# A change to a kernel

A Trainium2 kernel in Tile for eight cores. Each change is traced through the code before it is run; then its result is given, and at the end why.

## The inputs

From the reference program:

~~~python
D_MODEL = 2048
BATCH = 1
SEQ = 1024
DEPTH = 1
D_MIX = D_MODEL
SB_HEADS = 8
SB_HEAD_DIM = 128
SB_WIDTH = SB_HEADS * SB_HEAD_DIM
DF_HEADS = 8
DF_QK_DIM = 64
DF_V_DIM = 2 * DF_QK_DIM
DF_WIDTH = DF_HEADS * DF_V_DIM
ROPE_DIM = DF_QK_DIM // 4
ROPE_THETA = 500000.0
PLE_DIM = 256
Q_BLOCK = 128
NORM_EPS = 1e-6
SUBLN_EPS = 1e-5
LAMBDA_STD = 0.1
IN_SIZES = (SB_WIDTH, SB_WIDTH, SB_WIDTH, SB_WIDTH,
            DF_HEADS * 2 * DF_QK_DIM, DF_HEADS * 2 * DF_QK_DIM,
            DF_WIDTH, DF_WIDTH)
IN_COLS = sum(IN_SIZES)
kernel_name = "hybrid_stickbreak_diffattn_ple"
_drawn_inputs = setup_float32
def setup_float32(seed: int = 0) -> dict:
    key = jax.random.key(0)
    ks = jax.random.split(key, 16)
    f32 = jnp.float32
    nrm = lambda k, shape, scale: jax.random.normal(k, shape, f32) * scale
    return {
        "x": nrm(ks[0], (BATCH, SEQ, D_MODEL), 1.0),
        "p": nrm(ks[1], (DEPTH, BATCH, SEQ, PLE_DIM), 1.0),
        "norm_mix_g": 1.0 + nrm(ks[2], (DEPTH, D_MODEL), 0.02),
        "w_in": nrm(ks[3], (DEPTH, D_MODEL, IN_COLS), D_MODEL ** -0.5),
        "lambda_q1": nrm(ks[4], (DEPTH, DF_QK_DIM), LAMBDA_STD),
        "lambda_k1": nrm(ks[5], (DEPTH, DF_QK_DIM), LAMBDA_STD),
        "lambda_q2": nrm(ks[6], (DEPTH, DF_QK_DIM), LAMBDA_STD),
        "lambda_k2": nrm(ks[7], (DEPTH, DF_QK_DIM), LAMBDA_STD),
        "subln_g": 1.0 + nrm(ks[8], (DEPTH, DF_V_DIM), 0.02),
        "w_out": nrm(ks[9], (DEPTH, D_MIX, D_MODEL), D_MIX ** -0.5),
        "norm_ple_g": 1.0 + nrm(ks[10], (DEPTH, D_MODEL), 0.02),
        "w_ple_gate": nrm(ks[11], (DEPTH, D_MODEL, D_MODEL), D_MODEL ** -0.5),
        "w_ple_proj": nrm(ks[12], (DEPTH, PLE_DIM, D_MODEL), PLE_DIM ** -0.5),
        "norm_final_g": 1.0 + nrm(ks[13], (D_MODEL,), 0.02),
    }
def setup_float32(seed=0):
    import zlib
    import numpy as np
    out = dict(_drawn_inputs(seed))
    spreads = {}
    factors = {'norm_mix_g': 3.93,
     'lambda_k1': 6.312,
     'lambda_q2': 6.707,
     'subln_g': 69.371,
     'norm_ple_g': 200.0,
     'norm_final_g': 21.283,
     'p': 3.172,
     'w_ple_gate': 4.517,
     'w_ple_proj': 3.175}
    for name, (base, spread) in spreads.items():
        noise = np.random.default_rng([zlib.crc32(name.encode()), seed]).standard_normal(out[name].shape)
        drawn = base * np.exp(spread * noise) if base else spread * noise
        out[name] = __import__('jax').numpy.asarray(drawn.astype(out[name].dtype))
    for name, factor in factors.items():
        out[name] = (out[name] * factor).astype(out[name].dtype)
    return out
def setup_inputs():
    return {k: jnp.asarray(v).astype(jnp.bfloat16) for k, v in setup_float32(0).items()}
~~~

## The kernel

This version passes the check below. Parts that the changes do not touch are left out, as marked.

~~~python
import ml_dtypes
import numpy as np
import concourse.bass as bass
from concourse.libnrt import PhysicalAddress, get_dma_mask_from_physical, logical_to_physical_core_id
from concourse import mybir
F32 = mybir.dt.float32
BF16 = mybir.dt.bfloat16
F16 = mybir.dt.float16
AF = mybir.ActivationFunctionType
OP = mybir.AluOpType
AX = mybir.AxisListType
CORES = ("core_a", "core_b", "hbm")
S = 1024
D = 2048
NT = 8
KB = 16
# ... lines 17 to 22 left out
def _chip(arm):
# ... lines 24 to 27 left out
    free = {r: get_dma_mask_from_physical(arm.pa.phys, ph) for r, ph in enumerate(phys)}
# ... lines 29 to 33 left out
    for r in range(8):
        to.append((PhysicalAddress.from_phys(phys[r], node_id=node), masks[r]))
# ... lines 36 to 40 left out
def _rope_tables():
    inv = (500000.0 ** (-np.arange(0, 16, 2, dtype=np.float32) / 16.0)).astype(np.float32)
    ang = (np.arange(S, dtype=np.float32)[:, None] * inv[None, :]).astype(np.float32)
    c, s = np.cos(ang).T, np.sin(ang).T
    cos = np.ones((128, S), np.float32)
    sin = np.zeros((128, S), np.float32)
# ... lines 47 to 56 left out
def kernel(tc, ins, outs):
    nc = tc.nc
    x, p, w_in = ins["x"], ins["p"], ins["w_in"]
# ... lines 60 to 62 left out
    cos_d = nc.inline_tensor(cos_np, name="rope_cos")
    sin_d = nc.inline_tensor(sin_np, name="rope_sin")
# ... lines 65 to 67 left out
    tri_d = nc.inline_tensor(tri_np.astype(ml_dtypes.bfloat16), name="tri_tab")
    from contextlib import ExitStack
    with ExitStack() as st:
        big = st.enter_context(tc.tile_pool(name="big", bufs=1))
        con = st.enter_context(tc.tile_pool(name="con", bufs=1))
        tmp = st.enter_context(tc.tile_pool(name="tmp", bufs=2))
        sml = st.enter_context(tc.tile_pool(name="sml", bufs=4))
        psm = st.enter_context(tc.tile_pool(name="psm", bufs=2, space=bass.MemoryType.PSUM))
        K = 1024
        xT = [big.tile([128, S], BF16, name=f"xT{k}", tag=f"xT{k}", offset=k * 2 * K) for k in range(KB)]
        o = 32 * K
        wseg = {}
        for nm in ("sbk", "sbq", "dfk", "dfq", "sbg", "dfg"):
            wseg[nm] = big.tile([128, KB, 128], BF16, name="w" + nm, tag="w" + nm, offset=o)
            o += 4 * K
        wv = big.tile([128, KB, 256], BF16, name="wv", tag="wv", offset=o)
        o = 64 * K
        wo = [None] * KB
        for k in range(8):
            wo[k] = big.tile([128, D], BF16, name=f"wo{k}", tag=f"wo{k}", offset=o)
            o += 4 * K
        od = o
        xr = [big.tile([128, 2, S], BF16, name=f"xr{j}", tag=f"xr{j}", offset=od + (j % 4) * 4 * K) for j in range(8)]
        acc_a = big.tile([128, S], F32, name="acc_a", tag="acc_a", offset=od + 16 * K)
        acc_b = big.tile([128, S], F32, name="acc_b", tag="acc_b", offset=od + 20 * K)
        accb = big.tile([128, S], BF16, name="accb", tag="accb", offset=od + 24 * K)
        aoff = {}
        cur = 128 * K
        def at(nm, shape, dt, nbytes):
            nonlocal cur
            t = big.tile(shape, dt, name=nm, tag=nm, offset=cur)
            aoff[nm] = cur
            cur += nbytes
            return t
        def small(ap, shape, nm, dt=BF16, eng=None):
            t = con.tile(shape, dt, name=nm, tag=nm)
            (eng or nc.sync).dma_start(out=t[:], in_=ap)
            return t
        SEG = dict(sbq=0, sbk=1, sbv=2, sbg=3, dfq=4, dfk=5, dfv=6, dfg=7)
        w_r = w_in[0].rearrange("(kb p) n -> p kb n", p=128)
        def wsl(nm):
            return w_r[:, :, bass.ds(pid * 128 + SEG[nm] * 1024, 128)]
        gm_b = small(ins["norm_mix_g"][0].rearrange("(kb p) -> p kb", p=128), [128, KB], "gm_b", eng=nc.scalar)
        eye_f = small(eye_d[:, :], [128, 128], "eye_f", F32, nc.scalar)
        wst = []
        for j in range(8):
            if j % 2 == 0:
                for nm in ("sbk", "sbq"):
                    nc.sync.dma_start(out=wseg[nm][:, 2 * j:2 * j + 4, :], in_=wsl(nm)[:, 2 * j:2 * j + 4, :])
            nc.sync.dma_start_transpose(out=xr[j][:], in_=x[0, :, j * 256:(j + 1) * 256])
        nc.sync.dma_start(out=wv[:, :, 0:128], in_=wsl("sbv"))
        nc.sync.dma_start(out=wv[:, :, 128:256], in_=wsl("dfv"))
        for nm in ("dfk", "dfq"):
            nc.sync.dma_start(out=wseg[nm][:], in_=wsl(nm))
        cosT = big.tile([128, S], F32, name="cosT", tag="cosT", offset=od)
        sinT = big.tile([128, S], F32, name="sinT", tag="sinT", offset=od + 4 * K)
        wple = big.tile([128, 2, D], BF16, name="wple", tag="wple", offset=od + 24 * K)
        eye_b = con.tile([128, 128], BF16, name="eye_b")
        nc.vector.tensor_copy(eye_b[:], eye_f[:])
        gm = con.tile([128, KB], F32, name="gm")
        nc.vector.tensor_copy(gm[:], gm_b[:])
        ones = con.tile([128, 128], BF16, name="ones")
        nc.vector.memset(ones[:], 1.0)
        rstd = con.tile([128, NT], F32, name="rstd")
        qT = at("qT", [128, S], BF16, 2 * K)
        kT = at("kT", [128, S], BF16, 2 * K)
        sil_s = at("sil_s", [128, S], BF16, 2 * K)
        mix_s = at("mix_s", [128, S], BF16, 2 * K)
        rstd_bc = at("rstd_bc", [128, S], F32, 4 * K)
        qz = [at(f"qz{c}", [128, S], F16, 2 * K) for c in range(2)]
        kd = at("kd", [128, S], F16, 2 * K)
        sil_d = at("sil_d", [128, S], BF16, 2 * K)
        mix_d = at("mix_d", [128, S], BF16, 2 * K)
        v_sb = [at(f"v{t}", [128, 256], BF16, 512) for t in range(NT)]
        mhalf = con.tile([128, 1], F32, name="mhalf")
        nc.vector.memset(mhalf[:], -0.5)
        def rsqrt_pool(dst, ssum, n, eps):
            v = sml.tile([128, 1], F32, name="v", tag="v")
            nc.gpsimd.tensor_scalar(out=v[:], in0=ssum, scalar1=1.0 / n, scalar2=eps, op0=OP.mult, op1=OP.add)
            nc.gpsimd.tensor_tensor(out=dst, in0=v[:], in1=mhalf[:], op=OP.pow)
# ... lines 148 to 195 stand in the diff
            sg = tmp.tile([128, 512], F32, name="sg", tag="gs", bufs=3)
            nc.scalar.activation(sg[:], gs[:], AF.Tanh, scale=0.5)
            nc.gpsimd.tensor_scalar(out=gs[:], in0=gs[:], scalar1=0.5, scalar2=None, op0=OP.mult)
            nc.gpsimd.tensor_tensor(out=sg[:], in0=gs[:], in1=sg[:], op=OP.mult)
            nc.vector.tensor_tensor(out=dst[:, sl], in0=gs[:], in1=sg[:], op=OP.add)
        def proj_v(t):
            ps = psm.tile([128, 256], F32, name="pv", tag="p")
# ... lines 203 to 229 stand in the diff
                c1 = min(W, c0 + 512)
                nc.tensor.matmul(z[:, c0:c1], qT[:, i * 128:(i + 1) * 128], kT[:, c0:c1], start=True, stop=True)
            nb = tmp.tile([128, S], F32, name="nb", tag="f4")
            nc.scalar.activation(nb[:, 0:W], z[:, 0:W], AF.Tanh, scale=-0.5 * SB_SCALE)
            nc.vector.tensor_scalar(out=nb[:, 0:W], in0=nb[:, 0:W], scalar1=0.5, scalar2=0.5, op0=OP.mult, op1=OP.add)
            nc.gpsimd.affine_select(out=nb[:, i * 128:W], in_=nb[:, i * 128:W], pattern=[[-1, 128]],
                                    compare_op=OP.is_gt, fill=1.0, base=0, channel_multiplier=1)
            P = tmp.tile([128, S + 8], F32, name="P", tag="P")
# ... lines 238 to 258 stand in the diff
            nm = sml.tile([128, 2], F32, name="nm", tag="nm")
            for c in range(2):
                s = psm.tile([128, S], F32, name="s", tag="s")
                for c0 in range(0, W, 512):
                    c1 = min(W, c0 + 512)
                    last = c1 == W
# ... lines 265 to 283 stand in the diff
            ss = sml.tile([128, 1], F32, name="ss2", tag="ss")
            jk = tmp.tile([128, 128], F32, name="jk", tag="rb")
# ... lines 286 to 309 stand in the diff
        sub_b = small(ins["subln_g"][0].rearrange("(p o) -> p o", o=1), [128, 1], "sub_b")
        gsub = con.tile([128, 1], F32, name="gsub")
        nc.vector.tensor_scalar(out=gsub[:], in0=sub_b[:], scalar1=1.0 - LAMBDA_INIT, scalar2=None, op0=OP.mult)
        for nm in ("sbg", "dfg"):
# ... lines 314 to 326 stand in the diff
                    me, to = _chip(arm)
                    cc.remote_dma_fused([
                        bass.RemoteDMATransfer(
                            dma_engine_mask=mask, srcs=[src[:, r * 128:(r + 1) * 128]],
# ... lines 331 to 336 stand in the diff
        for c in range(2):
            nc.vector.scalar_tensor_tensor(out=jl[:], in0=lam_t[:, 2 * c, :], scalar=1.0, in1=lam_t[:, 2 * c + 1, :],
                                           op0=OP.mult, op1=OP.mult, accum_out=d12[:, c:c + 1])
# ... lines 340 to 396 stand in the diff
        for cb in range(4):
            cs = slice(cb * 512, (cb + 1) * 512)
            for k in range(8):
                nc.tensor.matmul(acc[cb], rec_d[:, k, :], wo[8 + k][:, cs], start=False, stop=(k == 7))
            nc.vector.tensor_tensor(out=hh[:, cs], in0=acc[cb], in1=xl[:, cs], op=OP.add)
            hg = tmp.tile([128, 512], BF16, name="hg", tag="q0")
            nc.vector.tensor_tensor(out=hg[:], in0=hh[:, cs], in1=gple[:, cs], op=OP.mult)
            jk = tmp.tile([128, 512], F32, name="jk2", tag="gs", bufs=3)
            nc.scalar.activation(jk[:], hh[:, cs], AF.Square, accum_out=ss4[:, cb:cb + 1])
            tp = psm.tile([128, 4, 128], BF16, name="htp", tag="t", bufs=1)
            for j in range(4):
                nc.tensor.transpose(tp[:, j, :], hg[:, j * 128:(j + 1) * 128], eye_b[:])
            nc.scalar.activation(hT[:, cb * 4:(cb + 1) * 4, :], tp[:], AF.Copy)
        sst = con.tile([128, 1], F32, name="sst")
        nc.vector.reduce_sum(out=sst[:], in_=ss4[:], axis=AX.X)
        rple = con.tile([128, 1], F32, name="rple")
        rsqrt_pool(rple[:], sst[:], D, 1e-6)
        nc.gpsimd.tensor_scalar(out=rple[:], in0=rple[:], scalar1=0.5, scalar2=None, op0=OP.mult)
        gfin = big.tile([128, D], BF16, name="gfin", tag="gfin", offset=od)
        nc.sync.dma_start(out=gfin[:], in_=ins["norm_final_g"][:].rearrange("(o d) -> o d", o=1).to_broadcast([128, D]))
        g01 = psm.tile([128, 2, 512], F32, name="g01", tag="s")
        g23 = psm.tile([128, 2, 512], F32, name="g23", tag="s")
        gac = [g01[:, 0, :], g01[:, 1, :], g23[:, 0, :], g23[:, 1, :]]
        h2g = big.tile([128, D], F32, name="h2g", tag="h2g", offset=aoff["rstd_bc"])
        st4 = con.tile([128, 4], F32, name="st4")
        for cb in range(4):
            for k in range(8):
                nc.tensor.matmul(gac[cb], hT[:, k, :], wg[k][:, cb * 512:(cb + 1) * 512], start=(k == 0), stop=False)
        for cb in range(4):
            cs = slice(cb * 512, (cb + 1) * 512)
            for k in range(8, KB):
                nc.tensor.matmul(gac[cb], hT[:, k, :], wg[k][:, cs], start=False, stop=(k == KB - 1))
            sg = tmp.tile([128, 512], F32, name="sg2", tag="gs", bufs=3)
            nc.scalar.activation(sg[:], gac[cb], AF.Tanh, scale=rple[:])
            nc.vector.scalar_tensor_tensor(out=sg[:], in0=sg[:], scalar=1.0, in1=ple[:, cs], op0=OP.add, op1=OP.mult)
            nc.vector.tensor_tensor(out=hh[:, cs], in0=hh[:, cs], in1=sg[:], op=OP.add)
            jk = tmp.tile([128, 512], F32, name="jk3", tag="gs", bufs=3)
            nc.scalar.activation(jk[:], hh[:, cs], AF.Square, accum_out=st4[:, cb:cb + 1])
            nc.gpsimd.tensor_tensor(out=h2g[:, cs], in0=hh[:, cs], in1=gfin[:, cs], op=OP.mult)
        stt = con.tile([128, 1], F32, name="stt")
        nc.vector.reduce_sum(out=stt[:], in_=st4[:], axis=AX.X)
        rfin = con.tile([128, 1], F32, name="rfin")
        rsqrt_pool(rfin[:], stt[:], D, 1e-6)
# ... lines 440 to 445 stand in the diff
                me = arm.logical % 8
                if me:
                    pa, mask = _to_first(arm)
                    cc.remote_dma(every[:, me, :], res[:], remote_sem=cc.sems[0], pid=pa.pnc, routing_id=pa.rid,
                                  dma_engine_mask=mask)
                else:
                    cc.wait_entry_barrier(synchronizes=[every[:]])
                    n = 0
                    for r in range(1, 8):
                        ph = logical_to_physical_core_id(arm.logical + r, arm.node_id_4, trn_type="TRN2")
                        n += bin(get_dma_mask_from_physical(ph, arm.pa.phys)).count("1")
                    nc.sync.dma_start(out=out[0, 0:128, :], in_=res[:])
                    cc.wait_inc(cc.sems[0], n, acquire=[every[:]])
                    for r in range(1, 8):
                        nc.sync.dma_start(out=out[0, r * 128:(r + 1) * 128, :], in_=every[:, r, :])
~~~

## The check

Each version is built for the chip and then run in the instruction-level simulator with its race detector on. The run must end, and the outputs must be finite and agree with the reference within bounds. A version can fail by a data race, a semaphore race, a deadlock, NaN or inf, wrong values, a read of memory that it has not written, or a refusal by the build. The simulator fills memory that was never written with NaN and refuses most reads of bytes that still belong to an earlier tile. Tile gives a tile its slot at its first write; tiles of one tag take their slots in the order in which the code first writes them, while other ready work may be reordered; a deadlock over slots is found when the kernel is built.

## Change 1, to the kernel above

~~~diff
--- before.py
+++ after.py
@@ -148,48 +148,63 @@
         def startup():
             kps = psm.tile([128, S], F32, name="kps", tag="s")
             qps = psm.tile([128, S], F32, name="qps", tag="s")
+            sqs = []
             for kb in range(KB):
                 raw = xr[kb // 2][:, kb % 2, :]
                 nc.vector.tensor_scalar(out=xT[kb][:], in0=raw, scalar1=gm[:, kb:kb + 1], scalar2=None, op0=OP.mult)
-                own = kb in (1, 3, 5, 7, 9)
                 if kb < 2:
-                    nc.scalar.activation((acc_b if own else acc_a)[:], raw, AF.Square)
+                    nc.scalar.activation((acc_b if kb else acc_a)[:], raw, AF.Square)
                 else:
-                    sq = tmp.tile([128, S], BF16, name="sq", tag="w2", bufs=3)
+                    sq = tmp.tile([128, S], BF16, name="sq", tag="w2", bufs=4)
                     nc.scalar.activation(sq[:], raw, AF.Square)
-                    if own:
+                    if kb in (3, 5, 7, 9):
                         nc.gpsimd.tensor_tensor(out=acc_b[:], in0=acc_b[:], in1=sq[:], op=OP.add)
+                    elif kb < 12:
+                        nc.vector.tensor_tensor(out=acc_a[:], in0=acc_a[:], in1=sq[:], op=OP.add)
                     else:
-                        dst = accb if kb == KB - 1 else acc_a
-                        nc.vector.tensor_tensor(out=dst[:], in0=acc_a[:], in1=sq[:], op=OP.add)
-                if kb == 12:
-                    nc.vector.tensor_tensor(out=acc_a[:], in0=acc_a[:], in1=acc_b[:], op=OP.add)
+                        sqs.append(sq)
+                if kb == 13:
+                    nc.vector.tensor_tensor(out=accb[:], in0=acc_a[:], in1=acc_b[:], op=OP.add)
+                    sqs.append(accb)
                 for nm, ps in (("sbk", kps), ("sbq", qps)):
                     for h in range(2):
                         sl = slice(h * 512, (h + 1) * 512)
                         nc.tensor.matmul(ps[:, sl], wseg[nm][:, kb, :], xT[kb][:, sl], start=(kb == 0), stop=(kb == KB - 1))
+            fill(1.0)
             rc_ps = psm.tile([128, NT], F32, name="rc_ps", tag="av", bufs=1)
             for t in range(NT):
-                nc.tensor.matmul(rc_ps[:, t:t + 1], accb[:, t * 128:(t + 1) * 128], ones[:, 0:1], start=True, stop=True)
+                for n, sq in enumerate(sqs):
+                    nc.tensor.matmul(rc_ps[:, t:t + 1], sq[:, t * 128:(t + 1) * 128], ones[:, 0:1],
+                                     start=(n == 0), stop=(n == len(sqs) - 1))
             nc.vector.tensor_scalar(out=rstd[:], in0=rc_ps[:], scalar1=1.0 / D, scalar2=1e-6, op0=OP.mult, op1=OP.add)
             nc.gpsimd.tensor_tensor(out=rstd[:], in0=rstd[:], in1=mhalf[:].to_broadcast([128, NT]), op=OP.pow)
+            fill(2.4)
+            ready.append(1)
+            release()
             for h in range(2):
                 sl = slice(h * 512, (h + 1) * 512)
-                rp = psm.tile([128, 512], F32, name="rp", tag="t", bufs=1)
+                rp = psm.tile([128, 512], F32, name="rp", tag="t" if h == 0 else "av", bufs=1)
                 for t in range(4):
                     nc.tensor.matmul(rp[:, t * 128:(t + 1) * 128], rstd[:, h * 4 + t:h * 4 + t + 1].to_broadcast([128, 128]),
                                      eye_f[:], start=True, stop=True)
                 nc.vector.tensor_copy(rstd_bc[:, sl], rp[:])
                 for ps, dst in ((kps, kT), (qps, qT)):
                     nc.vector.tensor_tensor(out=dst[:, sl], in0=ps[:, sl], in1=rstd_bc[:, sl], op=OP.mult)
-        def projT(nm, h):
+                fill(0.5)
+            fill(1.5)
+        later, held, ready = [], [], []
+        def release():
+            while held:
+                held.pop(0)()
+        def group(nm, h):
             ps = psm.tile([128, 512], F32, name="ps", tag="p")
             for kb in range(KB):
                 nc.tensor.matmul(ps[:], wseg[nm][:, kb, :], xT[kb][:, h * 512:(h + 1) * 512],
                                  start=(kb == 0), stop=(kb == KB - 1))
+                yield 0.263
             return ps
         def proj_gate(nm, h, dst):
-            ps = projT(nm, h)
+            ps = yield from group(nm, h)
             sl = slice(h * 512, (h + 1) * 512)
             gs = tmp.tile([128, 512], F32, name="gs", tag="gs", bufs=3)
             nc.vector.tensor_tensor(out=gs[:], in0=ps[:], in1=rstd_bc[:, sl], op=OP.mult)
@@ -203,27 +218,95 @@
             for kb in range(KB):
                 nc.tensor.matmul(ps[:], xT[kb][:, t * 128:(t + 1) * 128], wv[:, kb, :],
                                  start=(kb == 0), stop=(kb == KB - 1))
-            nc.scalar.activation(v_sb[t][:], ps[:], AF.Copy, scale=rstd[:, t:t + 1])
+                yield 0.131
+            held.append(lambda: nc.scalar.activation(v_sb[t][:], ps[:], AF.Copy, scale=rstd[:, t:t + 1]))
+            if ready:
+                release()
         def proj_rope(nm, h):
-            ps = projT(nm, h)
+            ps = yield from group(nm, h)
             sl = slice(h * 512, (h + 1) * 512)
             q0 = tmp.tile([128, 512], F16, name="q0", tag="q0")
             sc = DF_SCALE if nm == "dfq" else 1.0
             nc.vector.scalar_tensor_tensor(out=q0[:], in0=ps[:], scalar=sc, in1=rstd_bc[:, sl], op0=OP.mult, op1=OP.mult)
-            pr = psm.tile([128, 512], F32, name="pr", tag="p")
-            nc.tensor.matmul(pr[:], rot_b[:], q0[:], start=True, stop=True)
-            a = tmp.tile([128, 512], F32, name="ra", tag="gs", bufs=3)
-            nc.gpsimd.tensor_tensor(out=a[:], in0=q0[:], in1=cosT[:, sl], op=OP.mult)
-            b = tmp.tile([128, 512], F32, name="rbb", tag="gs", bufs=3)
-            nc.vector.tensor_tensor(out=b[:], in0=pr[:], in1=sinT[:, sl], op=OP.mult)
-            if nm == "dfq":
-                for c in range(2):
-                    r = slice(c * 64, c * 64 + 64)
-                    nc.gpsimd.tensor_tensor(out=qz[c][r, sl], in0=a[r, :], in1=b[r, :], op=OP.add)
-            else:
-                nc.gpsimd.tensor_tensor(out=kd[:, sl], in0=a[:], in1=b[:], op=OP.add)
+            def tail():
+                pr = psm.tile([128, 512], F32, name="pr", tag="p")
+                nc.tensor.matmul(pr[:], rot_b[:], q0[:], start=True, stop=True)
+                a = tmp.tile([128, 512], F32, name="ra", tag="gs", bufs=3)
+                nc.gpsimd.tensor_tensor(out=a[:], in0=q0[:], in1=cosT[:, sl], op=OP.mult)
+                b = tmp.tile([128, 512], F32, name="rbb", tag="gs", bufs=3)
+                nc.vector.tensor_tensor(out=b[:], in0=pr[:], in1=sinT[:, sl], op=OP.mult)
+                if nm == "dfq":
+                    for c in range(2):
+                        r = slice(c * 64, c * 64 + 64)
+                        nc.gpsimd.tensor_tensor(out=qz[c][r, sl], in0=a[r, :], in1=b[r, :], op=OP.add)
+                else:
+                    nc.gpsimd.tensor_tensor(out=kd[:, sl], in0=a[:], in1=b[:], op=OP.add)
+            later.append([6, tail])
+        ple = con.tile([128, D], BF16, name="ple")
+        def embed():
+            ptp = psm.tile([128, 2, 128], BF16, name="ptp", tag="t", bufs=1)
+            for k in range(2):
+                nc.tensor.transpose(ptp[:, k, :], p_s[:, k * 128:(k + 1) * 128], eye_b[:])
+            pT = con.tile([128, 2, 128], BF16, name="pT")
+            nc.scalar.activation(pT[:], ptp[:], AF.Copy)
+            def rest():
+                for cb in range(4):
+                    pq = psm.tile([128, 512], F32, name="pq", tag="p")
+                    for k in range(2):
+                        nc.tensor.matmul(pq[:], pT[:, k, :], wple[:, k, cb * 512:(cb + 1) * 512], start=(k == 0), stop=(k == 1))
+                    nc.scalar.activation(ple[:, cb * 512:(cb + 1) * 512], pq[:], AF.Copy, scale=0.5)
+            later.append([10, rest])
+            yield 0.2
+        def out_s(cb):
+            if cb < 2:
+                acc[cb] = psm.tile([128, 512], F32, name=f"acc{cb}", tag="p")[:]
+            elif cb == 2:
+                both = psm.tile([128, 2, 512], F32, name="acc23", tag="s")
+                acc[2], acc[3] = both[:, 0, :], both[:, 1, :]
+            for k in range(8):
+                nc.tensor.matmul(acc[cb], rec_s[:, k, :], wo[k][:, cb * 512:(cb + 1) * 512], start=(k == 0), stop=False)
+                yield 0.263
+        def sb_gate():
+            yield from proj_gate("sbg", 0, sil_s)
+            yield from proj_gate("sbg", 1, sil_s)
+        def df_gate():
+            yield from proj_gate("dfg", 0, sil_d)
+            yield from proj_gate("dfg", 1, sil_d)
+        acc = [None] * 4
+        streams = [(f"v{t}", proj_v(t)) for t in range(4)]
+        streams += [("dfk0", proj_rope("dfk", 0)), ("dfq0", proj_rope("dfq", 0))]
+        streams += [(f"v{t}", proj_v(t)) for t in range(4, 8)]
+        streams += [("dfk1", proj_rope("dfk", 1)), ("dfq1", proj_rope("dfq", 1))]
+        streams += [("sbg", sb_gate()), ("embed", embed()), ("dfg", df_gate())]
+        done = set()
+        sent = []
+        def step():
+            nm, g = streams[0]
+            try:
+                cost = next(g)
+            except StopIteration:
+                streams.pop(0)
+                done.add(nm)
+                return 0.0
+            for e in later:
+                e[0] -= 1
+            while later and later[0][0] <= 0:
+                later.pop(0)[1]()
+            return cost
+        debt = [0.0]
+        def fill(us):
+            debt[0] += us
+            while debt[0] > 0 and streams:
+                debt[0] -= step()
+        def need(*names):
+            for nm in names:
+                while nm not in done:
+                    debt[0] -= step()
+        def flush():
+            while later:
+                later.pop(0)[1]()
         av_all = big.tile([128, S], F32, name="av_all", tag="av_all", offset=od + 12 * K)
-        def sb_tile(i):
+        def sb_a(i):
             W = (i + 1) * 128
             z = psm.tile([128, S], F32, name="z", tag="s")
             for c0 in range(0, W, 512):
@@ -238,21 +321,29 @@
             nc.vector.memset(P[:, W:W + 1], 1.0)
             nc.vector.tensor_tensor_scan(out=P[:, 0:W][:, ::-1], data0=nb[:, 0:W][:, ::-1],
                                          data1=zero[:, 0:1].to_broadcast([128, W]), initial=1.0, op0=OP.mult, op1=OP.add)
-            w = tmp.tile([128, S], BF16, name="w", tag="w2", bufs=3)
+            w = tmp.tile([128, S], BF16, name="w", tag="w2", bufs=4)
             (nc.gpsimd if i % 2 else nc.vector).tensor_tensor(out=w[:, 0:W], in0=P[:, 1:W + 1], in1=P[:, 0:W], op=OP.subtract)
+            yield
             tp = psm.tile([128, S], BF16, name="tp", tag="t", bufs=1)
             for j in range(i + 1):
                 nc.tensor.transpose(tp[:, j * 128:(j + 1) * 128], w[:, j * 128:(j + 1) * 128], eye_b[:])
-            wT = tmp.tile([128, S], BF16, name="wT", tag="w2", bufs=3)
+            wT = tmp.tile([128, S], BF16, name="wT", tag="w2", bufs=4)
             nc.scalar.activation(wT[:, 0:W], tp[:, 0:W], AF.Copy)
+            need(f"v{i}")
+            yield
             av = psm.tile([128, 128], F32, name="av", tag="av", bufs=1)
             for j in range(i + 1):
                 nc.tensor.matmul(av[:], v_sb[j][:, 0:128], wT[:, j * 128:(j + 1) * 128], start=(j == 0), stop=(j == i))
             nc.vector.tensor_copy(av_all[:, i * 128:(i + 1) * 128], av[:])
+            yield
         def sb_finish(i):
             sl = slice(i * 128, (i + 1) * 128)
             nc.gpsimd.tensor_tensor(out=mix_s[:, sl], in0=av_all[:, sl], in1=sil_s[:, sl], op=OP.mult)
-        def df_tile(i):
+        def df_a(i):
+            need("dfk0", "dfq0", *(("dfk1", "dfq1") if i > 3 else ()))
+            fill(1.6)
+            if later:
+                flush()
             W = (i + 1) * 128
             pp = tmp.tile([128, 2, S], BF16, name="pp", tag="f4")
             sm = sml.tile([128, 2], F32, name="sm", tag="sm")
@@ -265,19 +356,24 @@
                     nc.tensor.matmul(s[:, c0:c1], qz[c][:, i * 128:(i + 1) * 128], kd[:, c0:c1], start=True, stop=not last)
                     if last:
                         nc.tensor.matmul(s[:, i * 128:W], eye_b[:], tri_b[:], start=False, stop=True)
+                if c == 0:
+                    fill(0.5)
                 nc.vector.tensor_reduce(out=nm[:, c:c + 1], in_=s[:, 0:W], axis=AX.X, op=OP.max, negate=True)
                 nc.scalar.activation(pp[:, c, 0:W], s[:, 0:W], AF.Exp, bias=nm[:, c:c + 1], accum_out=sm[:, c:c + 1])
             rc = sml.tile([128, 2], F32, name="rc", tag="rc")
             nc.vector.reciprocal(rc[:], sm[:])
             rr = sml.tile([128, 1], F32, name="rr", tag="rr")
             nc.vector.scalar_tensor_tensor(out=rr[:], in0=sm[:, 0:1], scalar=nlam[:, 0:1], in1=rc[:, 1:2], op0=OP.mult, op1=OP.mult)
-            a = tmp.tile([128, S], BF16, name="a", tag="w2", bufs=3)
+            a = tmp.tile([128, S], BF16, name="a", tag="w2", bufs=4)
             nc.vector.scalar_tensor_tensor(out=a[:, 0:W], in0=pp[:, 1, 0:W], scalar=rr[:, 0:1], in1=pp[:, 0, 0:W], op0=OP.mult, op1=OP.add)
+            yield
             tp = psm.tile([128, S], BF16, name="tp", tag="t", bufs=1)
             for j in range(i + 1):
                 nc.tensor.transpose(tp[:, j * 128:(j + 1) * 128], a[:, j * 128:(j + 1) * 128], eye_b[:])
-            aT = tmp.tile([128, S], BF16, name="aT", tag="w2", bufs=3)
+            aT = tmp.tile([128, S], BF16, name="aT", tag="w2", bufs=4)
             nc.scalar.activation(aT[:, 0:W], tp[:, 0:W], AF.Copy)
+            need(f"v{i}")
+            yield
             av = psm.tile([128, 128], F32, name="av", tag="av", bufs=1)
             for j in range(i + 1):
                 nc.tensor.matmul(av[:], aT[:, j * 128:(j + 1) * 128], v_sb[j][:, 128:256], start=(j == 0), stop=(j == i))
@@ -286,24 +382,21 @@
             nc.scalar.activation(jk[:], av[:], AF.Square, scale=rc[:, 0:1], accum_out=ss[:])
             r2 = sml.tile([128, 1], F32, name="r2", tag="r2")
             rsqrt_pool(r2[:], ss[:], 128, 1e-5)
-            on = tmp.tile([128, 128], BF16, name="on", tag="on", bufs=8)
-            df_on[i] = on
-            nc.vector.tensor_scalar(out=on[:], in0=av[:], scalar1=rc[:, 0:1], scalar2=r2[:], op0=OP.mult, op1=OP.mult)
+            nc.vector.tensor_scalar(out=mix_d[:, i * 128:(i + 1) * 128], in0=av[:], scalar1=rc[:, 0:1], scalar2=r2[:], op0=OP.mult, op1=OP.mult)
+            yield
         def df_finish(i):
             tq = psm.tile([128, 128], BF16, name="tq", tag="av", bufs=1)
-            on = df_on[i]
-            nc.tensor.transpose(tq[:], on[:], eye_b[:])
             sl = slice(i * 128, (i + 1) * 128)
+            nc.tensor.transpose(tq[:], mix_d[:, sl], eye_b[:])
             nc.vector.scalar_tensor_tensor(out=mix_d[:, sl], in0=tq[:], scalar=gsub[:, 0:1], in1=sil_d[:, sl], op0=OP.mult, op1=OP.mult)
         zero = con.tile([128, 1], F32, name="zero")
         nc.gpsimd.memset(zero[:], 0.0)
         for c in range(2):
             nc.gpsimd.memset(qz[c][:], 0.0)
-        startup()
+        rec_s = con.tile([128, 8, 128], BF16, name="rec_s")
+        rec_d = con.tile([128, 8, 128], BF16, name="rec_d")
         rot_b = small(rot_d[:, :], [128, 128], "rot_b", F16)
         tri_b = small(tri_d[:, :], [128, 128], "tri_b")
-        nc.sync.dma_start(out=cosT[:], in_=cos_d[:, :])
-        nc.sync.dma_start(out=sinT[:], in_=sin_d[:, :])
         lam_t = con.tile([128, 4, 64], BF16, name="lam_t")
         for n, nm in enumerate(("lambda_q1", "lambda_k1", "lambda_q2", "lambda_k2")):
             nc.sync.dma_start(out=lam_t[:, n, :], in_=ins[nm][:, :].to_broadcast([128, 64]))
@@ -314,13 +407,10 @@
             nc.sync.dma_start(out=wseg[nm][:], in_=wsl(nm))
         for k in range(8):
             nc.sync.dma_start(out=wo[k][:], in_=ins["w_out"][0, k * 128:(k + 1) * 128, :])
-        nc.sync.dma_start(out=wple[:], in_=ins["w_ple_proj"][0].rearrange("(kb p) n -> p kb n", p=128))
         xl = con.tile([128, D], BF16, name="xl")
         nc.sync.dma_start(out=xl[:], in_=x[0, bass.ds(pid * 128, 128), :])
         p_s = small(p[0, 0], [128, 256], "p_s")
         gple = small(ins["norm_ple_g"][:, :].to_broadcast([128, D]), [128, D], "gple")
-        rec_s = con.tile([128, 8, 128], BF16, name="rec_s")
-        rec_d = con.tile([128, 8, 128], BF16, name="rec_d")
         def a2a(dst, src):
             with tc.collective(replica_groups=GROUPS, shared_outs=[dst[:]], sems=1) as cc:
                 for arm in tc.SwitchCoreId([mybir.EngineType.Pool], n=256):
@@ -331,6 +421,12 @@
                             dsts=[bass.Dst(dst[:, me, :], rid=pa.rid, pnc=pa.pnc, write_sem=cc.sems[0].sem)])
                         for r, (pa, mask) in enumerate(to)])
                 cc.wait_inc(cc.sems[0], 16, acquire=[dst[:]])
+        manual = tc.manual_schedule(engines={mybir.EngineType.PE})
+        manual.__enter__()
+        startup()
+        nc.sync.dma_start(out=cosT[:], in_=cos_d[:, :])
+        nc.sync.dma_start(out=sinT[:], in_=sin_d[:, :])
+        nc.sync.dma_start(out=wple[:], in_=ins["w_ple_proj"][0].rearrange("(kb p) n -> p kb n", p=128))
         nlam = con.tile([128, 1], F32, name="nlam")
         d12 = con.tile([128, 2], F32, name="d12")
         jl = con.tile([128, 64], F32, name="jl")
@@ -340,57 +436,43 @@
         e12 = con.tile([128, 2], F32, name="e12")
         nc.scalar.activation(e12[:], d12[:], AF.Exp)
         nc.vector.scalar_tensor_tensor(out=nlam[:], in0=e12[:, 1:2], scalar=-LAMBDA_INIT, in1=e12[:, 0:1], op0=OP.add, op1=OP.subtract)
-        df_on = {}
-        for i in range(4):
-            proj_v(i)
-            sb_tile(i)
-        proj_rope("dfk", 0)
-        proj_rope("dfq", 0)
-        for i in range(4):
-            proj_v(i + 4)
-            sb_tile(i + 4)
-            df_tile(i)
-        proj_rope("dfk", 1)
-        proj_rope("dfq", 1)
-        df_tile(4)
-        df_tile(5)
-        proj_gate("sbg", 0, sil_s)
-        proj_gate("sbg", 1, sil_s)
+        seq = [("s", 0), ("s", 1), ("s", 2), ("s", 3), ("d", 0), ("s", 4), ("d", 1), ("s", 5), ("d", 2), ("s", 6),
+               ("d", 3), ("s", 7), ("d", 7), ("d", 6), ("d", 5), ("d", 4)]
+        amount = [3.6] * 4 + [2.0] * 8 + [4.4] * 4 + [2.0] * 2
+        live = []
+        for n in range(len(seq) + 2):
+            f = amount[n]
+            if n < len(seq):
+                kind, i = seq[n]
+                g = (sb_a if kind == "s" else df_a)(i)
+                live.append(g)
+                next(g)
+            fill(f * 0.4)
+            if n >= 2:
+                next(live[n - 2])
+                fill(f * 0.3)
+                next(live[n - 2])
+            fill(f * 0.3)
+            if "sbg" in done and n > 13 and not sent:
+                sent.append(1)
+                for i in range(NT):
+                    sb_finish(i)
+                a2a(rec_s, mix_s)
+                streams.extend((f"o{c}", out_s(c)) for c in range(4))
+        need("dfg")
+        flush()
+        fill(2.2)
         for i in range(NT):
-            sb_finish(i)
-        a2a(rec_s, mix_s)
-        df_tile(6)
-        df_tile(7)
-        for h in range(2):
-            proj_gate("dfg", h, sil_d)
-            for i in range(h * 4, h * 4 + 4):
-                df_finish(i)
+            df_finish(i)
         a2a(rec_d, mix_d)
+        need("o0", "o1", "o2", "o3")
         for k in range(8, 16):
             wo[k] = big.tile([128, D], BF16, name=f"wo{k}", tag=f"wo{k}", offset=od + (k - 8) * 4 * K)
-        order = [8, 9, 10, 11, 12, 13, 14, 15]
-        ptp = psm.tile([128, 2, 128], BF16, name="ptp", tag="t", bufs=1)
-        for k in range(2):
-            nc.tensor.transpose(ptp[:, k, :], p_s[:, k * 128:(k + 1) * 128], eye_b[:])
-        pT = con.tile([128, 2, 128], BF16, name="pT")
-        nc.vector.tensor_copy(pT[:], ptp[:])
-        ple = con.tile([128, D], BF16, name="ple")
-        for cb in range(4):
-            pq = psm.tile([128, 512], F32, name="pq", tag="p")
-            for k in range(2):
-                nc.tensor.matmul(pq[:], pT[:, k, :], wple[:, k, cb * 512:(cb + 1) * 512], start=(k == 0), stop=(k == 1))
-            nc.scalar.activation(ple[:, cb * 512:(cb + 1) * 512], pq[:], AF.Copy, scale=0.5)
-        for k in order:
-            nc.sync.dma_start(out=wo[k][:], in_=ins["w_out"][0, k * 128:(k + 1) * 128, :])
         wg = [big.tile([128, D], BF16, name=f"wg{k}", tag=f"wg{k}", offset=(k * 4 + 32) % 64 * K) for k in range(KB)]
-        for k in range(KB):
-            nc.sync.dma_start(out=wg[k][:], in_=ins["w_ple_gate"][0, k * 128:(k + 1) * 128, :])
-        acc01 = [psm.tile([128, 512], F32, name=f"acc{c}", tag="p") for c in range(2)]
-        acc23 = psm.tile([128, 2, 512], F32, name="acc23", tag="s")
-        acc = [acc01[0][:], acc01[1][:], acc23[:, 0, :], acc23[:, 1, :]]
-        for cb in range(4):
-            for k in range(8):
-                nc.tensor.matmul(acc[cb], rec_s[:, k, :], wo[k][:, cb * 512:(cb + 1) * 512], start=(k == 0), stop=False)
+        for w_, k in [(wo, 12), (wo, 13), (wo, 10), (wg, 0), (wg, 1), (wo, 14), (wo, 15), (wo, 8), (wo, 9), (wg, 2), (wg, 3),
+                      (wg, 6), (wg, 7), (wo, 11), (wg, 4), (wg, 5)] + [(wg, k) for k in range(8, 16)]:
+            src = ins["w_out" if w_ is wo else "w_ple_gate"]
+            nc.sync.dma_start(out=w_[k][:], in_=src[0, k * 128:(k + 1) * 128, :])
         hT = big.tile([128, KB, 128], BF16, name="hT", tag="hT", offset=aoff["kd"])
         hh = big.tile([128, D], F32, name="hh", tag="hh", offset=aoff["qT"])
         ss4 = con.tile([128, 4], F32, name="ss4")
@@ -440,6 +522,7 @@
         res = big.tile([128, D], BF16, name="res", tag="res", offset=aoff["kd"] + 4 * K)
         nc.vector.tensor_scalar(out=res[:, 0:1024], in0=h2g[:, 0:1024], scalar1=rfin[:], scalar2=None, op0=OP.mult)
         nc.scalar.activation(res[:, 1024:2048], h2g[:, 1024:2048], AF.Copy, scale=rfin[:])
+        manual.__exit__(None, None, None)
         every = big.tile([128, 8, D], BF16, name="every", tag="every", offset=64 * K)
         with tc.collective(replica_groups=GROUPS, shared_outs=[every[:]], sems=1) as cc:
             for arm in tc.SwitchCoreId([mybir.EngineType.Pool, mybir.EngineType.SP], n=256):
~~~

### Trace

1. Hunks in order.
   - `startup`: the sum of squares is split over `acc_a`, `acc_b`, `accb` and a list `sqs`. Tag "w2" goes to 4 slots, `rc_ps` accumulates several operands, `fill`/`release` calls are added, and the second `rp` moves to tag "av".
   - Projections become generators; `held`, `later` and `streams` are new; the rope tail is deferred. `embed` and `out_s` are new streams.
   - `sb_tile`/`df_tile` become three-stage generators. `on` goes away and `mix_d` holds its data.
   - Parameter DMAs move before `startup()`. `cosT`, `sinT` and `wple` DMAs stay after it. PE order is fixed by `manual_schedule`.
   - Main loop: `seq`, `amount`, `live`. The `rec_s` send moves into the loop. Weight loads are reordered.
   - `manual.__exit__` comes before the last collective.

2. Does the sum of squares still count each block once? `acc_a` takes kb 0, 2, 4, 6, 8, 10, 11; `acc_b` takes 1, 3, 5, 7, 9; `sqs` takes 12, 13, 14, 15. At `kb == 13`, `accb = acc_a + acc_b` joins `sqs`. That is 16 blocks, none twice. Four `sq` tiles stay live at once in tag "w2", and `bufs=4` holds them. The older `sq` tiles are read by adds emitted earlier.

3. `rc_ps`: for each t, five matmuls run with start on n=0 and stop on n=4. All eight groups share a bank. The Trainium skill's PSUM page says a start clears the bits of the whole bank but not the data. Since t is the outer loop, group t is finished before group t+1 clears. Each column keeps its sum.

4. PSUM total: "s" is 2 slots of 2 banks, "p" 2 of 1, "t" 1, "av" 1, making 8. The new `rp` in "av" follows `rc_ps`, whose only reader is the `rstd` op, emitted before it. No bank is added.

5. Can `held` choke tag "p" in startup? A v group holds its slot until `release()`. `fill(1.0)` makes 8 steps of 0.131 (debt -0.048); `fill(2.4)` makes 18 more. So 26 matmuls: v0 has 16 and v1 has 10. Only two "p" tiles exist when `ready.append(1)` and `release()` run. v2 starts in the second `fill(0.5)`, after v0's ACT read is emitted. That read needs `rstd`, written by earlier PE, DVE and Pool work. No cycle.

6. Can a stream in startup read `cosT` or `wple` before their DMAs are emitted? Startup fills sum to 5.9, about 45 steps; v0 to v3 alone take 64. Ropes start only in the main loop. `nlam` is likewise written before the first `df_a`. `cosT` lies on `xr` bytes and `wple` on `accb`; both DMAs stand after `startup()`, after the last reads. The names `later`, `held`, `ready`, `release` and `fill` are bound before the call.

7. Deferred tails and "p": dfk0's tail runs six steps into dfq0. Live then are dfq0's `ps` and `pr`; dfk0's `ps` was already read when `q0` was emitted. Two slots suffice. `rest` of `embed` writes four `pq` inside a dfg group: one slot is the group's and each `pq` is read by ACT before the next needs the other. Tile takes slots from a free pool, so the half-done group's slot is not demanded. `q0` has two slots and at most two are live.

8. Tile pipeline. Each generator has three yields and gets three `next` calls: one at n, two at n+2. `len(amount)` is 4+8+4+2 = 18, equal to `len(seq) + 2`. In "w2" at step n: w(n), w(n-1), w(n-2), then wT(n-2) make four. When w(n) is written, w(n-3) and wT(n-3) have had their last readers emitted at n-1. `rc` lives two trips, so three are live in the four `sml` slots. `nb`, `pp` and `P` die in the first stage.
   - "t" and "av": `tp` is read by ACT before anything else is emitted; `av` is read before the yield; `ptp` also. One slot is enough.

9. Do the reads meet written data? `need(f"v{i}")` comes before `av` reads `v_sb[j]` for j up to i. The v streams finish in ascending order and release once `ready` is set. `df_a(i)` needs dfk0/dfq0, and dfk1/dfq1 for i > 3, then calls `flush()`, so `qz` and `kd` writes are emitted before `s` reads them. For i ≤ 3 only columns below 512 are read, which half 0 wrote.

10. Is the first send reached, and late enough? The last sb tile is n=11, and its third stage runs at n=13; the send needs n > 13. Costs through sbg are 16.8 + 16.8 + 8.4 = 42. Credit before n=14 is 5.9 + 12.24 + 16 + 8.8, plus six `df_a` fills of 2.1 (12.6), about 55.5. So sbg, embed and dfg (50.6) are all finished by n=13, and the send happens at n=14. `streams` is then extended, so `need("o0", ...)` finds work.

11. The unused debt makes `fill(1.6)` at n=15 run all of `out_s` at once. Does PE then block for ever on `rec_s`? The exchange needs `mix_s`, from `av_all` (n ≤ 13) and `sil_s`, all before it in PE order. Every core has the same order, and each core's sends stand before its wait. No send needs a later matmul. PE only stalls.
    - `acc0` and `acc1` take both "p" slots for good, but no "p" user follows: ropes, `pq` and gates are over. `acc23` takes one "s" slot; the remaining `s` tiles are each read by the max and Exp before the next is written, so one slot serves them. `g23` waits for `acc23`, whose last read precedes it.

12. `mix_d` in place: `df_a` writes the normalised block to `mix_d[:, sl]`; `df_finish` transposes it into `tq`, then DVE overwrites the block from `tq`. The overwrite depends on the transpose, hence on its read. The old `on` values are the same BF16 numbers. `sil_d` is complete by `need("dfg")`.

13. Space: "w2" adds one 2 KiB slot, and "on" (8 × 256 B) removes 2 KiB. `ple`, `rec_s` and `rec_d` only move. No growth.

14. Late overlays. `wo[8..15]` cover od to od+32K: tables, `av_all`, accumulators and `wple`. Their DMAs follow all ropes, `sb_finish` and `flush()` with `rest`. `wg` covers `wseg`, `wv` and `xT`, read last by streams already done. The load list names wo 8 to 15 and wg 0 to 15 once each. `hT` on `kd`/`sil_d` and `hh` on `qT`..`mix_s` come after their readers in code. The waits at the remote sends sit in `a2a`, whose printed body is unchanged.

15. New operands: Pool gets only SBUF tensors; `held` copies and the `pT` copy read PSUM on ACT, which is legal. `ple` on ACT was there before. Internals of `manual_schedule` are not printed, and nothing rests on them beyond PE order.

16. Weighing: no fault was followed to a failure. The riskiest new access is `out_s` reading `rec_s` in fixed PE order while holding "p" and "s" slots; `sent.append(1)` under `n > 13` with `a2a(rec_s, mix_s)` before the streams are extended closes it. Next is tag "p" in startup, closed by 26 steps being under 32. The forecast is a pass, the residual risk being slot order in the builder.

Verdict before the run: it passes the check (chance of passing: 84 in 100).

### Result

The version passed the check.

## Why change 1 passed

A near version deadlocked:

~~~text
concourse.bass_interp.DeadlockException: Deadlock detected!
Tile P_556 (needed by I-557, InstMemset from kernel.py::314) is waiting for a slot of tag 'P' (without tag= or offset=, a tile's tag is its name) of pool 'tmp' (bufs=2); all of that tag's slots are held by P_498, P_534.
Tile accb_152 (needed by I-353, InstTensorTensor from kernel.py::167) is waiting for a slot of tag 'accb' (without tag= or offset=, a tile's tag is its name) of pool 'big' (bufs=1); live tiles on the bytes of that tag's free slots: wple_179.
[cut]
~~~

From that version to this one (the hunks that bear on the fault; 4 others are left out):

~~~diff
--- before.py
+++ after.py
@@ -403,5 +408,4 @@
         for k in range(8):
             nc.sync.dma_start(out=wo[k][:], in_=ins["w_out"][0, k * 128:(k + 1) * 128, :])
-        nc.sync.dma_start(out=wple[:], in_=ins["w_ple_proj"][0].rearrange("(kb p) n -> p kb n", p=128))
         xl = con.tile([128, D], BF16, name="xl")
         nc.sync.dma_start(out=xl[:], in_=x[0, bass.ds(pid * 128, 128), :])
@@ -421,4 +425,7 @@
         manual.__enter__()
         startup()
+        nc.sync.dma_start(out=cosT[:], in_=cos_d[:, :])
+        nc.sync.dma_start(out=sinT[:], in_=sin_d[:, :])
+        nc.sync.dma_start(out=wple[:], in_=ins["w_ple_proj"][0].rearrange("(kb p) n -> p kb n", p=128))
         nlam = con.tile([128, 1], F32, name="nlam")
         d12 = con.tile([128, 2], F32, name="d12")
~~~

The riskiest place is the shared bytes at `od + 24 * K`: `accb` (2 KiB) and `wple` (8 KiB) both start there. Tile gives a tile its slot at its first write, so whichever is written first owns those bytes until its last reader.

In this version `startup()` writes and reads `accb`, and only after that call does `nc.sync.dma_start(out=wple[:], ...)` stand. `accb` can then be written first, and the pass bears this out; its readers, the `rc_ps` matmuls, need nothing of `wple`.

In the near version that DMA stood before `startup()`. `wple` took the bytes first, and the message says so: `accb_152` (I-353, the add that writes `accb`) waits, and the live tile on its bytes is `wple_179`. The readers of `wple` are the matmuls in `rest`. Under `manual_schedule` they come on the PE after the `rc_ps` matmuls, which read `accb`. That closes the cycle.

The line on `P_556` is likely a consequence: the scan into `P` needs `nb`, hence the `z` matmuls, and under `manual_schedule` these come on the PE after the same `rc_ps` matmuls. The message does not name that link.

The deciding rule is the check's own, slot at first write, with the byte overlap taken from the code. The kernel before the change also issued the `wple` DMA after `startup()`.

The trace in hindsight. The forecast was right. Step 6 decided it: "`wple` on `accb`; both DMAs stand after `startup()`, after the last reads" is, for `wple`, the placement that the near version broke. It closed the matter as an overlay of reads and did not trace what the opposite order would do, and step 16 ranked `out_s` and tag "p" as riskier. The recount gives 26 matmuls by the release, 50.6 of stream cost against 55.5 of credit, and four live "w2" tiles. Step 7's free-pool remark agrees with the message, which speaks of a tag's free slots; step 15 left `manual_schedule` unseen. The pass settles for the build that tags "p", "s" and "w2" do not deadlock. What a chip does was not run.

To carry over. When a load moves across the code that uses another tile at an overlapping `offset`, compare the order of the two first writes. Then check that the earlier owner's last reader does not sit, in a fixed engine order, behind an instruction that needs the later tile.
